# A gMLP layer then a stick-breaking attention layer with DeepNorm residuals

A Trainium2 kernel in Tile, and a series of changes to it. Each change is traced through the code, then its result is given.

The kernel keeps the transposed activations in SBUF as a high part and a low part, `xTh` and `xTl`, and forms most matrix products from three matmuls of such parts in PSUM. Weights stream in chunks through `wraw`, are split by the Scalar and Vector engines into `wspl`, and the first four contraction blocks of many products go through a seven-product scheme in `block`. Layer one builds `v`, `g` and `u` tiles, mixes `v` with the masked spatial weights, transposes the gated result and projects it into the residual tiles `rt`. Layer two makes keys, queries, values and gates four heads at a time, masks softplus scores with `diag`, sums them with triangular matmuls and weights the values. Long-lived and temporary tiles share 25 `big` slots, and the framework's dependency tracking generates all semaphores, with `order` and `issue_after` adding issue order only.

## The reference

~~~python
import jax, jax.numpy as jnp
from jax import lax
import numpy as np
D_MODEL = 2048
BATCH = 1
SEQ = 256
DEPTH = 2
N_A_LAYERS = DEPTH // 2
N_B_LAYERS = DEPTH - N_A_LAYERS
CHUNK = 128
A_EXPAND = 2
A_WIDTH = A_EXPAND * D_MODEL
A_GROUPS = 8
A_GROUP_DIM = A_WIDTH // A_GROUPS
B_HEADS = 16
B_HEAD_DIM = D_MODEL // B_HEADS
B_WIDTH = B_HEADS * B_HEAD_DIM
Q_BLOCK = 128
DN_ALPHA = (2.0 * DEPTH) ** 0.25
DN_BETA = (8.0 * DEPTH) ** -0.25
LN_EPS = 1e-5
kernel_name = "yoco_gmlp_stickbreaking_deepnorm"
def layer_norm(x, g, b):
    xf = x.astype(jnp.float32)
    mu = jnp.mean(xf, axis=-1, keepdims=True)
    xc = xf - mu
    var = jnp.mean(xc * xc, axis=-1, keepdims=True)
    y = xc * lax.rsqrt(var + LN_EPS) * g.astype(jnp.float32) + b.astype(jnp.float32)
    return y.astype(x.dtype)
def gmlp_mixer(x, w_in, b_in, vln_g, vln_b, w_s, b_s, w_out):
    bsz, seq, _ = x.shape
    h = x @ w_in + b_in
    u, v, g = jnp.split(h, 3, axis=-1)
    u = jax.nn.gelu(u)
    v = layer_norm(jax.nn.gelu(v), vln_g, vln_b)
    n_chunks = seq // CHUNK
    v = v.reshape(bsz, n_chunks, CHUNK, A_GROUPS, A_GROUP_DIM)
    causal = jnp.tril(jnp.ones((CHUNK, CHUNK), dtype=bool))
    w = jnp.where(causal[None], w_s, jnp.zeros_like(w_s))
    mixed = jnp.einsum('gts,bcsge->bctge', w, v) + b_s.T[None, None, :, :, None]
    s = u * mixed.reshape(bsz, seq, A_WIDTH)
    return (s * jax.nn.silu(g)) @ w_out
def stick_breaking_attention(q, k, v):
    seq = q.shape[2]
    scale = B_HEAD_DIM ** -0.5
    outs = []
    for blk in range(seq // Q_BLOCK):
        q0 = blk * Q_BLOCK
        kend = q0 + Q_BLOCK
        qb = q[:, :, q0:kend].astype(jnp.float32)
        kb = k[:, :, :kend].astype(jnp.float32)
        vb = v[:, :, :kend].astype(jnp.float32)
        z = jnp.einsum('bhtd,bhsd->bhts', qb, kb) * scale
        t_idx = q0 + jnp.arange(Q_BLOCK)[:, None]
        s_idx = jnp.arange(kend)[None, :]
        past = s_idx < t_idx
        log_keep = jnp.where(past, -jax.nn.softplus(z), 0.0)
        after = lax.cumsum(log_keep, axis=log_keep.ndim - 1, reverse=True) - log_keep
        log_w = jax.nn.log_sigmoid(z) + after
        wts = jnp.where(past, jnp.exp(log_w), 0.0)
        outs.append(jnp.einsum('bhts,bhsd->bhtd', wts, vb))
    return jnp.concatenate(outs, axis=2)
def stick_breaking_mixer(x, k, v, w_in, w_out):
    bsz, seq, _ = x.shape
    h = x @ w_in
    q, g = jnp.split(h, 2, axis=-1)
    q = q.reshape(bsz, seq, B_HEADS, B_HEAD_DIM).transpose(0, 2, 1, 3)
    o = stick_breaking_attention(q, k, v).astype(x.dtype)
    o = o.transpose(0, 2, 1, 3).reshape(bsz, seq, B_WIDTH)
    return (o * jax.nn.silu(g)) @ w_out
def setup_inputs(seed: int = 0) -> dict:
    key = jax.random.key(seed)
    ks = jax.random.split(key, 16)
    f32 = jnp.float32
    x = jax.random.normal(ks[0], (BATCH, SEQ, D_MODEL), f32)
    a_w_in = jax.random.normal(ks[1], (N_A_LAYERS, D_MODEL, 3 * A_WIDTH), f32) * D_MODEL ** -0.5
    a_b_in = 0.02 * jax.random.normal(ks[2], (N_A_LAYERS, 3 * A_WIDTH), f32)
    a_vln_g = 1.0 + 0.02 * jax.random.normal(ks[3], (N_A_LAYERS, A_WIDTH), f32)
    a_vln_b = 0.02 * jax.random.normal(ks[4], (N_A_LAYERS, A_WIDTH), f32)
    a_w_s = jax.random.normal(ks[5], (N_A_LAYERS, A_GROUPS, CHUNK, CHUNK), f32) * CHUNK ** -0.5
    a_b_s = 1.0 + 0.02 * jax.random.normal(ks[6], (N_A_LAYERS, A_GROUPS, CHUNK), f32)
    a_w_out = jax.random.normal(ks[7], (N_A_LAYERS, A_WIDTH, D_MODEL), f32) * (A_WIDTH ** -0.5 * DN_BETA)
    kv_w = jax.random.normal(ks[8], (D_MODEL, 2 * B_WIDTH), f32) * D_MODEL ** -0.5
    b_w_in = jax.random.normal(ks[9], (N_B_LAYERS, D_MODEL, 2 * B_WIDTH), f32) * D_MODEL ** -0.5
    b_w_out = jax.random.normal(ks[10], (N_B_LAYERS, B_WIDTH, D_MODEL), f32) * (B_WIDTH ** -0.5 * DN_BETA)
    ln_g = 1.0 + 0.02 * jax.random.normal(ks[11], (DEPTH, D_MODEL), f32)
    ln_b = 0.02 * jax.random.normal(ks[12], (DEPTH, D_MODEL), f32)
    return {"x": x, "a_w_in": a_w_in, "a_b_in": a_b_in, "a_vln_g": a_vln_g, "a_vln_b": a_vln_b,
            "a_w_s": a_w_s, "a_b_s": a_b_s, "a_w_out": a_w_out, "kv_w": kv_w,
            "b_w_in": b_w_in, "b_w_out": b_w_out, "ln_g": ln_g, "ln_b": ln_b}
def reference(x, a_w_in, a_b_in, a_vln_g, a_vln_b, a_w_s, a_b_s, a_w_out, kv_w,
              b_w_in, b_w_out, ln_g, ln_b):
    bsz, seq, _ = x.shape
    k = None
    v = None
    for layer in range(DEPTH):
        if layer < N_A_LAYERS:
            i = layer
            y = gmlp_mixer(x, a_w_in[i], a_b_in[i], a_vln_g[i], a_vln_b[i],
                           a_w_s[i], a_b_s[i], a_w_out[i])
        else:
            if layer == N_A_LAYERS:
                kv = x @ kv_w
                k, v = jnp.split(kv, 2, axis=-1)
                k = k.reshape(bsz, seq, B_HEADS, B_HEAD_DIM).transpose(0, 2, 1, 3)
                v = v.reshape(bsz, seq, B_HEADS, B_HEAD_DIM).transpose(0, 2, 1, 3)
            j = layer - N_A_LAYERS
            y = stick_breaking_mixer(x, k, v, b_w_in[j], b_w_out[j])
        x = layer_norm(DN_ALPHA * x + y, ln_g[layer], ln_b[layer])
    return x
_drawn_inputs = setup_inputs
def setup_inputs(seed=0):
    import zlib
    import numpy as np
    out = dict(_drawn_inputs(seed))
    spreads = {}
    factors = {'a_b_in': 8.0, 'a_vln_g': 8.0, 'a_vln_b': 8.0, 'a_b_s': 8.0}
    for name, (base, spread) in spreads.items():
        noise = np.random.default_rng([zlib.crc32(name.encode()), seed]).standard_normal(out[name].shape)
        drawn = base * np.exp(spread * noise) if base else spread * noise
        out[name] = __import__('jax').numpy.asarray(drawn.astype(out[name].dtype))
    for name, factor in factors.items():
        out[name] = (out[name] * factor).astype(out[name].dtype)
    return out
~~~

## The kernel

This version passes the check below.

~~~python
from contextlib import ExitStack
from itertools import zip_longest
import concourse.bass as bass
import concourse.tile as tile
from concourse import mybir
from concourse.masks import make_identity
from concourse._compat import with_exitstack
F32 = mybir.dt.float32
F32R = mybir.dt.float32r
AF = mybir.ActivationFunctionType
ALU = mybir.AluOpType
PSUM = bass.MemoryType.PSUM
P = 128
D = 2048
S = 256
NTOK = S // P
AW = 4096
G = 8
NT = 512
KD = D // P
KA = AW // P
HEADS = 16
HPT = NT // P
ALPHA = 4.0 ** 0.25
EPS = 1e-5
SCALE = float(P) ** -0.5
CK = 2
WB = 5
HPINS = {6: (0, 1)}
TAIL = 7
LAST = 3
HEAD = 7
ACT_M = (1, 3)
PINS = {4: (0, 1), 5: (2, 3)}
WARM = 5
NP = 2
def plan(nk, hooks={}):
    each = (nk - 2 * NP) // CK
    steps = ["P1", "Q5", "P2", 1, "P6", 1, "U3", "P7", 1, 1, "Q3"] + [1] * (each - 4) + [0, "Q4"] + [0] * (each - 1)
    return [x for i, s in enumerate(steps) for x in [s, *hooks.get(i, ())]]
@with_exitstack
def trunk_kernel(ctx, tc, x, xT, w_in, b_in, vln_g, vln_b, w_sT, b_sT, w_out, kv_w, bw_in, bw_out, ln_g, ln_b, ln_gT, ln_bT, out):
    nc = tc.nc
    const = ctx.enter_context(tc.tile_pool(name="const", bufs=1))
    lead = ctx.enter_context(tc.tile_pool(name="lead", bufs=1))
    wraw = ctx.enter_context(tc.tile_pool(name="wraw", bufs=6))
    wspl = ctx.enter_context(tc.tile_pool(name="wspl", bufs=WB))
    big = ctx.enter_context(tc.tile_pool(name="big", bufs=25))
    bcp = ctx.enter_context(tc.tile_pool(name="bcp", bufs=3))
    small = ctx.enter_context(tc.tile_pool(name="small", bufs=2))
    ps_acc = ctx.enter_context(tc.tile_pool(name="ps_acc", bufs=4, space=PSUM))
    ps_aux = ctx.enter_context(tc.tile_pool(name="ps_aux", bufs=4, space=PSUM))
    uid = [0]
    def nm(s):
        uid[0] += 1
        return f"{s}_{uid[0]}"
    def big_tile(shape, dt, s):
        return big.tile(shape, dt, tag="big", name=nm(s))
    def aux(s):
        return ps_aux.tile([P, NT], F32, tag="aux", name=nm(s))
    def acc_bank(s):
        return ps_acc.tile([P, NT], F32, tag="acc", name=nm(s))
    last_w = []
    def bcast(row, q=nc.gpsimd, after=None):
        t = bcp.tile([P, NT], F32, tag="bc", name=nm("bc"))
        d = q.dma_start(t, row.partition_broadcast(P))
        if after:
            order(after, d)
        return t
    def split(hi, lo, src):
        h = nc.scalar.copy(hi, src)
        return h, nc.vector.tensor_tensor(out=lo, in0=src, in1=hi.bitcast(F32), op=ALU.subtract)
    def order(*ins):
        for a, b in zip(ins, ins[1:]):
            tc.add_manual_dep(b.ins, a.ins.name,
                              mybir.DependencyInfo(mybir.DependencyClass.NoSync, mybir.DependencyReason.DATA),
                              reason="issue order")
    def mm3(acc, ah, al, bh, bl, start, stop, **kw):
        first = nc.tensor.matmul(acc, lhsT=ah, rhs=bh, start=start, stop=False, **kw)
        nc.tensor.matmul(acc, lhsT=ah, rhs=bl, start=False, stop=False, **kw)
        nc.tensor.matmul(acc, lhsT=al, rhs=bh, start=False, stop=stop, **kw)
        return first
    lead.tile([P, P // 8], F32, name="pad")
    xT2 = lead.tile([P, KD, 2, S], F32R, name="xT2")
    xTh, xTl = xT2[:, :, 0, :], xT2[:, :, 1, :]
    ident = lead.tile([P, P], F32, name="ident")
    ntri = lead.tile([P, P], F32R, name="ntri")
    nones = lead.tile([P, P], F32R, name="nones")
    make_identity(nc, ident)
    zrow = big_tile([P, 512], F32, "zrow")
    nc.vector.memset(zrow, 0.0)
    eps_t = const.tile([P, 1], F32, name="eps_t")
    nc.vector.memset(eps_t, EPS)
    lut = small.tile([P, 1], F32, tag="lut", name="lut", bufs=1)
    nc.scalar.activation(lut, eps_t, AF.Gelu_apprx_tanh)
    wz = big_tile([P, 512], F32R, "wz")
    nc.vector.tensor_copy(wz, zrow)
    warm = aux("warm")
    for i in range(WARM):
        nc.tensor.matmul(warm[:, 0:512], lhsT=wz[:, 0:P], rhs=wz, start=(i == 0), stop=(i == WARM - 1))
    def load_chunk(wv, c, col0, spill=False, ahead=None):
        r = wraw.tile([P, CK, NT], F32, tag="raw", name=nm("raw"))
        src = wv[:, c * CK : (c + 1) * CK, col0 : col0 + NT]
        if not ahead:
            last_w[:] = [nc.sync.dma_start(r, src)]
        if spill:
            wh, wl = big_tile([P, CK, NT], F32R, "wh"), big_tile([P, CK, NT], F32R, "wl")
        else:
            wh = wspl.tile([P, CK, NT], F32R, tag="wh", name=nm("wh"))
            wl = wspl.tile([P, CK, NT], F32R, tag="wl", name=nm("wl"))
        if ahead:
            steps = []
            for j in range(CK):
                x_split = ahead(j - CK)
                nc.sync.dma_start(r[:, j, :], src[:, j, :])
                steps += [split(wh[:, j, :], wl[:, j, :], r[:, j, :]), x_split]
            for engine in zip(*steps):
                order(*engine)
        else:
            split(wh, wl, r)
        return wh, wl
    def gemm(w, col0, nk, stat, evac, tail=0, head=0, ahead=None, halves=False, cuts=1, after=None):
        w_ = NT // cuts
        accs = [ps_acc.tile([P, w_ if tok else NT], F32, tag="acc", name=nm("acc")) for tok in range(NTOK)]
        wv = w.rearrange("(k p) n -> p k n", p=P)
        nch = nk // CK
        wh, wl = [None] * nch, [None] * nch
        def load(c):
            halve = halves and c == 0
            if ahead and not halve:
                ahead(c)
            wh[c], wl[c] = load_chunk(wv, c, col0, spill=nch - tail <= c < nch - WB or c < head - WB, ahead=ahead if halve else None)
        full = [(slice(0, NT), accs[0])], [(slice(0, w_), accs[1])]
        for i in range(1, cuts):
            full[1].append((slice(i * w_, (i + 1) * w_), ps_aux.tile([P, w_], F32, tag="aux", name=nm("acc"))))
        def use(c, toks, pieces=full):
            first = None
            for j in range(CK):
                k = c * CK + j
                sh, sl = stat(k)
                for tok in toks:
                    ts = slice(tok * P, (tok + 1) * P)
                    for cs, acc in pieces[tok]:
                        m = mm3(acc, sh[:, ts], sl[:, ts], wh[c][:, j, cs], wl[c][:, j, cs],
                                start=(k == 0), stop=(k == nk - 1))
                        first = first or m
            return first
        both = list(range(NTOK))
        for c in range(head):
            if c < head - WB:
                load(c)
            else:
                with tc.issue_after(after[0][0] if c < 6 else after[1][0]):
                    load(c)
            first = use(c, [0])
            for m in HPINS.get(c, ()):
                order(after[1][1][m], first)
        for c in range(head):
            use(c, [1])
        for c in range(head, nch - tail):
            load(c)
            use(c, both)
        for c in range(nch - tail, nch):
            load(c)
            use(c, [0])
        if tail:
            pins = evac(0, accs[0]) or {}
            for cs, acc in full[1]:
                for c in range(nch - tail, nch):
                    first = use(c, [1], (None, [(cs, acc)]))
                    for t in pins.get(c - (nch - tail), ()):
                        order(t, first)
                evac(1, acc, cs)
        else:
            for tok in both:
                evac(tok, accs[tok])
    kw = dict(skip_group_check=True)
    def a_forms(h, l, p):
        raw = big_tile([P, 2 * p, S], F32, "ar")
        nc.vector.tensor_tensor(out=raw, in0=h.bitcast(F32), in1=l.bitcast(F32), op=ALU.add)
        a11, a21, a12, a22 = [raw[:, k * p : (k + 1) * p, t * P : (t + 1) * P] for k in range(2) for t in range(2)]
        f = big_tile([P, 4, p, P], F32, "af")
        fh, fl = big_tile([P, 4, p, P], F32R, "afh"), big_tile([P, 4, p, P], F32R, "afl")
        for i, (a, b, op) in enumerate([(a21, a22, ALU.subtract), (f[:, 0], a11, ALU.subtract),
                                        (a11, a21, ALU.subtract), (a12, f[:, 1], ALU.add)]):
            nc.vector.tensor_tensor(out=f[:, i], in0=a, in1=b, op=op)
        split(fh, fl, f)
        return fh, fl
    def block(w, cols, nk, stat, forms, p, plan, snap, final):
        wv = w.rearrange("(k p) n -> p k n", p=P)
        b = [None] * 4
        def bank(i):
            if b[i] is None:
                b[i] = (aux if i in (1, 2) else acc_bank)("acc")
                return b[i], True
            return b[i], False
        def load(k, half):
            r = wraw.tile([P, CK, NT], F32, tag="raw", name=nm("raw"))
            nc.sync.dma_start(r[:, 0:p, :], wv[:, k : k + p, cols[half] : cols[half] + NT])
            return r[:, 0:p, :]
        def add(dst, src):
            nc.vector.tensor_tensor(out=dst, in0=dst, in1=src, op=ALU.add)
        raw = {}
        def product(i, src, a):
            wh = wspl.tile([P, CK, NT], F32R, tag="wh", name=nm("wh"))
            wl = wspl.tile([P, CK, NT], F32R, tag="wl", name=nm("wl"))
            split(wh[:, 0:p, :], wl[:, 0:p, :], src)
            acc, new = bank(i)
            for j in range(p):
                ah, al = a(j)
                mm3(acc, ah, al, wh[:, j, :], wl[:, j, :], new and j == 0, j == p - 1, **kw)
            return acc
        def quarter(k0, tok):
            def a(j):
                return tuple(t[:, tok * P : (tok + 1) * P] for t in stat(k0 + j))
            return a
        def form(i):
            return lambda j: (forms[0][:, i, j, :], forms[1][:, i, j, :])
        def P1():
            raw["x"], raw["y"], raw["z"] = load(0, 0), load(0, 1), load(p, 1)
            snap("P1", product(1, raw["x"], quarter(0, 0)))
            add(raw["x"], raw["y"])
        def Q5():
            snap("Q5", product(2, raw["x"], form(0)))
            add(raw["x"], raw["z"])
        def U3():
            add(raw["y"], raw["z"])
        def P2():
            raw["w"] = load(p, 0)
            product(0, raw["w"], quarter(p, 0))
        def P6():
            snap("P6", product(1, raw["x"], form(1)))
            add(raw["x"], raw["w"])
        def P7():
            snap("P7", product(1, raw["y"], form(2)))
        def Q3():
            product(2, raw["z"], form(3))
        def Q4():
            product(1, raw["x"], quarter(p, 1))
        steps = dict(P1=P1, Q5=Q5, P2=P2, P6=P6, U3=U3, P7=P7, Q3=Q3, Q4=Q4)
        left = {h: [2 * p + c * CK for c in range((nk - 2 * p) // CK)] for h in (0, 1)}
        def use(half, k0, wh, wl, toks):
            first = None
            for j in range(CK):
                k = k0 + j
                sh, sl = stat(k)
                for tok in toks:
                    ts = slice(tok * P, (tok + 1) * P)
                    acc, new = bank(2 * half + tok)
                    m = mm3(acc, sh[:, ts], sl[:, ts], wh[:, j, :], wl[:, j, :], new, k == nk - 1, **kw)
                    first = first or m
            return first
        for s in plan:
            if callable(s) or isinstance(s, str):
                steps.get(s, s)()
                continue
            k = left[s].pop(0)
            wh, wl = load_chunk(wv, k // CK, cols[s])
            use(s, k, wh, wl, (1, 0) if s else (0, 1))
            if not left[s]:
                for tok in range(NTOK):
                    final(tok, s, b[2 * s + tok])
    snapped = []
    def bias_block(w, cols, nk, stat, forms, p, plan, dst, then):
        def snap(name, acc):
            d = dst(*dict(P1=(0, 0), Q5=(1, 1), P6=(0, 1), P7=(1, 1))[name])
            snapped[:] = [nc.vector.tensor_tensor(out=d, in0=d, in1=acc, op=ALU.add if name in ("P1", "Q5") else ALU.subtract)]
        def final(tok, half, acc):
            d = dst(tok, half)
            nc.vector.tensor_tensor(out=d, in0=d, in1=acc, op=ALU.add)
            then(tok, half)
        block(w, cols, nk, stat, forms, p, plan, snap, final)
    def rsqrt_var(mv, s, fill=None):
        ve = small.tile([P, 1], F32, tag="ve", name=nm("ve"))
        nc.vector.tensor_scalar(out=ve, in0=mv[:, 1:2], scalar1=EPS, scalar2=None, op0=ALU.add)
        sd = small.tile([P, 1], F32, tag="sd", name=nm("sd"))
        nc.scalar.activation(sd, ve, AF.Sqrt)
        y0 = small.tile([P, 1], F32, tag="y0", name=nm("y0"))
        fillers = fill() if fill else []
        chain = [nc.vector.reciprocal(y0, sd)]
        t = small.tile([P, 1], F32, tag="nt", name=nm("nt"))
        chain.append(nc.vector.tensor_scalar(out=t, in0=y0, scalar1=y0, scalar2=ve, op0=ALU.mult, op1=ALU.mult))
        t2 = small.tile([P, 1], F32, tag="nt2", name=nm("nt2"))
        chain.append(nc.vector.tensor_scalar(out=t2, in0=t, scalar1=-0.5, scalar2=1.5, op0=ALU.mult, op1=ALU.add))
        y1 = small.tile([P, 1], F32, tag="y1", name=nm(s))
        chain.append(nc.vector.tensor_tensor(out=y1, in0=y0, in1=t2, op=ALU.mult))
        order(*[i for pair in zip_longest(fillers, chain) for i in pair if i is not None])
        return y1, chain[-1]
    def aggregate(stats, s, fill=None):
        mv = small.tile([P, 2], F32, tag="mv", name=nm("mv"))
        nc.vector.bn_aggr(mv, stats)
        return mv, *rsqrt_var(mv, s, fill and (lambda: fill(mv)))
    def ln_apply(dst, src, mv, rstd, g, b):
        nc.vector.scalar_tensor_tensor(out=dst, in0=src, scalar=mv[:, 0:1], in1=g, op0=ALU.subtract, op1=ALU.mult)
        nc.vector.scalar_tensor_tensor(out=dst, in0=dst, scalar=rstd, in1=b, op0=ALU.mult, op1=ALU.add)
    xTv = xT.rearrange("(k p) t -> p k t", p=P)
    def load_xT(a, b, q):
        xr = big_tile([P, b - a, S], F32, "xTr")
        q.dma_start(xr, xTv[:, a:b, :])
        for i in range(a, b, 2):
            e = min(i + 2, b)
            done = split(xTh[:, i:e, :], xTl[:, i:e, :], xr[:, i - a : e - a, :])
        return done
    def xstat(k):
        return xTh[:, k, :], xTl[:, k, :]
    def x_ahead(c):
        if c < 0:
            return load_xT(c + CK, c + CK + 1, nc.scalar)
        else:
            load_xT(c * CK, (c + 1) * CK, nc.sync)
    def bias_tile(s, c, q, after=None):
        t = big_tile([P, NTOK, NT], F32, s)
        for tok in range(NTOK):
            d = q.dma_start(t[:, tok, :], b_in[c : c + NT].partition_broadcast(P))
            if after:
                order(after, d)
        return t
    vt = []
    vstats = big_tile([P, NTOK, G, 6], F32, "vstats")
    for n in range(2):
        v = big_tile([P, NTOK, NT], F32, "v")
        vt.append(v)
        bias = []
        def ahead(c, n=n, bias=bias):
            if n == 0 and c < 0:
                return x_ahead(c)
            if n == 0:
                x_ahead(c)
            if c == 5:
                bias.append(bcast(b_in[AW + n * NT : AW + (n + 1) * NT], nc.sync, after=last_w[0]))
        def evac_v(tok, acc, v=v, bias=bias, n=n):
            nc.vector.tensor_tensor(out=v[:, tok, :], in0=acc, in1=bias[0], op=ALU.add)
            nc.scalar.activation(v[:, tok, :], v[:, tok, :], AF.Gelu_apprx_tanh)
            nc.vector.bn_stats(vstats[:, tok, n, :], v[:, tok, :])
        gemm(w_in, AW + n * NT, KD, xstat, evac_v, ahead=ahead, halves=n == 0)
        if n == 0:
            ahead_v = [bias_tile("v", AW + (n + i) * NT, nc.sync) for i in range(2, 4)]
            xforms = a_forms(xTh[:, 0 : 2 * NP, :], xTl[:, 0 : 2 * NP, :], NP)
    wsh = big_tile([P, G, P], F32R, "wsh")
    wsl = big_tile([P, G, P], F32R, "wsl")
    for n in range(2, G, 2):
        pair = list(ahead_v)
        vt += pair
        def next_v(n=n):
            if n + 2 < G:
                ahead_v[:] = [bias_tile("v", AW + (n + i) * NT, nc.sync, after=last_w[0]) for i in range(2, 4)]
            else:
                wsr = big_tile([P, G, P], F32, "wsr")
                order(last_w[0], nc.sync.dma_start(wsr, w_sT.rearrange("g s t -> s g t")))
                nc.gpsimd.affine_select(out=wsr, in_=wsr, pattern=[[0, G], [1, P]], base=0, channel_multiplier=-1,
                                        compare_op=ALU.is_ge, fill=0.0)
                split(wsh, wsl, wsr)
        def v_then(tok, half, pair=pair, n=n):
            d = pair[1 - half][:, tok, :]
            nc.scalar.activation(d, d, AF.Gelu_apprx_tanh)
            nc.vector.bn_stats(vstats[:, tok, n + 1 - half, :], d)
        bias_block(w_in, (AW + (n + 1) * NT, AW + n * NT), KD, xstat, xforms, NP, plan(KD, {14: [next_v]}),
                   lambda tok, half, pair=pair: pair[1 - half][:, tok, :], v_then)
    bs = const.tile([P, G], F32, name="bs")
    nc.sync.dma_start(bs, b_sT)
    vmv, vrs = [], []
    def v_stats():
        for tok in range(NTOK):
            m, r, _ = aggregate(vstats[:, tok, :, :], f"vrs{tok}")
            m2 = const.tile([P, 2], F32, name=f"vmv{tok}")
            r2 = const.tile([P, 1], F32, name=f"vrstd{tok}")
            nc.vector.tensor_copy(m2, m)
            nc.vector.tensor_copy(r2, r)
            vmv.append(m2)
            vrs.append(r2)
    zTh, zTl = [], []
    vsp = {}
    def v_norm(n):
        gam = bcast(vln_g[n * NT : (n + 1) * NT])
        bet = bcast(vln_b[n * NT : (n + 1) * NT])
        v = vt[n]
        vsp[n] = vh, vl = big_tile([P, NTOK, NT], F32R, "vh"), big_tile([P, NTOK, NT], F32R, "vl")
        with tc.issue_after(snapped[0].ins):
            for tok in range(NTOK):
                ln_apply(v[:, tok, :], v[:, tok, :], vmv[tok], vrs[tok], gam, bet)
                split(vh[:, tok, :], vl[:, tok, :], v[:, tok, :])
    def z_transpose(gt):
        zh = big_tile([P, HPT, S], F32R, "zh")
        zl = big_tile([P, HPT, S], F32R, "zl")
        zTh.append(zh)
        zTl.append(zl)
        for half in range(2):
            tp = aux("ztp")
            for kk in range(2):
                for tok in range(NTOK):
                    c = (2 * half + kk) * P
                    nc.tensor.transpose(out=tp[:, (kk * NTOK + tok) * P : (kk * NTOK + tok + 1) * P],
                                        in_=gt[:, tok, c : c + P], identity=ident)
            hs = slice(2 * half, 2 * half + 2)
            split(zh[:, hs, :], zl[:, hs, :], tp.rearrange("p (k t) -> p k t", k=2))
    zforms = []
    def z_forms():
        zforms.extend(a_forms(zTh[0], zTl[0], NP))
    after_block = []
    for n in range(G):
        cols = (2 * AW + n * NT, n * NT)
        gt, u = [bias_tile(t, c, nc.gpsimd) for t, c in zip("gu", cols)]
        def ug_then(tok, half, gt=gt, u=u, n=n):
            if half:
                vh, vl = vsp[n]
                nc.scalar.activation(u[:, tok, :], u[:, tok, :], AF.Gelu_apprx_tanh)
                mp = aux("mix")
                mm3(mp, wsh[:, n, :], wsl[:, n, :], vh[:, tok, :], vl[:, tok, :], True, True)
                nc.vector.scalar_tensor_tensor(out=u[:, tok, :], in0=mp, scalar=bs[:, n : n + 1], in1=u[:, tok, :],
                                               op0=ALU.add, op1=ALU.mult)
            else:
                nc.scalar.activation(gt[:, tok, :], gt[:, tok, :], AF.Silu)
                nc.vector.tensor_tensor(out=gt[:, tok, :], in0=gt[:, tok, :], in1=u[:, tok, :], op=ALU.mult)
        hooks = {3: after_block, 9: [v_stats] * (n == 0) + [lambda n=n: v_norm(n)], 16: [z_forms] * (n == G - 1)}
        bias_block(w_in, cols, KD, xstat, xforms, NP, plan(KD, hooks),
                   lambda tok, half, gt=gt, u=u: (gt, u)[half][:, tok, :], ug_then)
        after_block = [lambda gt=gt: z_transpose(gt)]
    def residual_gemm(w, nk, stat, forms, rt, layer, finish, fill=None, cuts=1, hooks={}):
        groups = 3 + cuts
        stats = [small.tile([P, groups, 6], F32, tag=f"st{tok}{cuts}", name=nm("st"), bufs=1) for tok in range(NTOK)]
        gb, evacs = [], []
        def load_gb():
            for m in range(4):
                cs = slice(m * NT, (m + 1) * NT)
                lt = big_tile([P, 2, NT], F32, "lgb")
                g, b = lt[:, 0, :], lt[:, 1, :]
                nc.gpsimd.dma_start(g, ln_g[layer, cs].partition_broadcast(P))
                nc.gpsimd.dma_start(b, ln_b[layer, cs].partition_broadcast(P))
                gb.append((g, b))
        def snap(name, acc, n):
            tok, half = dict(P1=(0, 0), Q5=(1, 1), P6=(0, 1), P7=(1, 1))[name]
            r = rt[n + 1 - half][:, tok, :]
            if name == "P7":
                nc.vector.tensor_tensor(out=r, in0=r, in1=acc, op=ALU.subtract)
            else:
                nc.vector.scalar_tensor_tensor(out=r, in0=r, scalar=ALPHA, in1=acc, op0=ALU.mult,
                                               op1=ALU.subtract if name == "P6" else ALU.add)
        for n in range(4):
            last = n == 3
            paired = n < 2
            def evac(tok, acc, cs=slice(0, NT), n=n, last=last, paired=paired):
                r = rt[n][:, tok, cs]
                with tc.high_priority():
                    if paired and (tok, n % 2) != (1, 1):
                        nc.vector.tensor_tensor(out=r, in0=r, in1=acc, op=ALU.add)
                    else:
                        nc.vector.scalar_tensor_tensor(out=r, in0=r, scalar=ALPHA, in1=acc, op0=ALU.mult, op1=ALU.add)
                    if last and cuts > 1 and tok == 0:
                        for i in range(cuts):
                            nc.vector.bn_stats(stats[tok][:, n + i, :], rt[n][:, tok, i * NT // cuts : (i + 1) * NT // cuts])
                    else:
                        nc.vector.bn_stats(stats[tok][:, n + cs.start * cuts // NT, :], r)
                    if last and cs.stop == NT:
                        mv, rstd, ins = aggregate(stats[tok], "lrs", fill and (lambda mv: fill(tok, mv, gb)))
                        return finish(tok, mv, rstd, gb, ins)
            if not paired:
                if last:
                    load_gb()
                gemm(w, n * NT, nk, stat, evac, tail=TAIL if last else 0, cuts=cuts if last else 1)
            elif n % 2:
                ends = evacs.pop(), evac
                block(w, (n * NT, (n - 1) * NT), nk, stat, forms, NP, plan(nk, hooks),
                      lambda name, acc, n=n: snap(name, acc, n - 1),
                      lambda tok, half, acc, ends=ends: ends[1 - half](tok, acc))
            else:
                evacs.append(evac)
        return gb
    xv = x.rearrange("(c p) n -> p c n", p=P)
    rt = []
    for n in range(4):
        r = big_tile([P, NTOK, NT], F32, "r")
        nc.gpsimd.dma_start(r, xv[:, :, n * NT : (n + 1) * NT])
        rt.append(r)
    gT = const.tile([P, KD], F32, name="gT")
    bT = const.tile([P, KD], F32, name="bT")
    nc.gpsimd.dma_start(gT, ln_gT)
    nc.gpsimd.dma_start(bT, ln_bT)
    anchor = []
    def center(tok, mv, gb, m):
        r = rt[m][:, tok, :]
        return nc.vector.scalar_tensor_tensor(out=r, in0=r, scalar=mv[:, 0:1], in1=gb[m][0], op0=ALU.subtract, op1=ALU.mult)
    def fill1(tok, mv, gb):
        return [center(tok, mv, gb, m) for m in range(1)]
    def finish1(tok, mv, rstd, gb, ins):
        last = []
        anchor.append((ins.ins, last))
        for m in range(4):
            r = rt[m][:, tok, :]
            g, b = gb[m]
            with tc.issue_after(ins.ins):
                if m in ACT_M:
                    nc.vector.tensor_scalar(out=r, in0=r, scalar1=mv[:, 0:1], scalar2=rstd, op0=ALU.subtract, op1=ALU.mult)
                else:
                    if m >= 1:
                        center(tok, mv, gb, m)
                    nc.vector.scalar_tensor_tensor(out=r, in0=r, scalar=rstd, in1=b, op0=ALU.mult, op1=ALU.add)
            tp = aux("xtp")
            for kk in range(4):
                c = slice(kk * P, (kk + 1) * P)
                t = nc.tensor.transpose(out=tp[:, c], in_=r[:, c], identity=ident)
            last.append(t)
            if m in ACT_M:
                xf = bcp.tile([P, NT], F32, tag="bc", name=nm("xf"))
                for kk in range(4):
                    c, k = slice(kk * P, (kk + 1) * P), 4 * m + kk
                    nc.scalar.activation(xf[:, c], tp[:, c], AF.Identity, scale=gT[:, k : k + 1], bias=bT[:, k : k + 1])
                tp = xf
            ks, ts = slice(4 * m, 4 * m + 4), slice(tok * P, (tok + 1) * P)
            split(xTh[:, ks, ts], xTl[:, ks, ts], tp.rearrange("p (k t) -> p k t", k=4))
        return {c: [last[m] for m in ms] for c, ms in PINS.items()}
    def zstat(k):
        return zTh[k // HPT][:, k % HPT, :], zTl[k // HPT][:, k % HPT, :]
    gb0 = residual_gemm(w_out, KA, zstat, zforms, rt, 0, finish1, fill=fill1, hooks={3: after_block})
    tri_f = bcp.tile([P, P], F32, tag="bc", name="tri_f")
    nc.vector.memset(tri_f, -1.0)
    nc.vector.tensor_copy(nones, tri_f)
    nc.gpsimd.affine_select(out=tri_f, in_=tri_f, pattern=[[-1, P]], base=0, channel_multiplier=1,
                            compare_op=ALU.is_ge, fill=0.0)
    nc.vector.tensor_copy(ntri, tri_f)
    SC = S + P
    CUMSUM = {3: 0, 5: 1}
    def padded(s):
        t = big_tile([P, 2, NT], F32R, s)
        nc.vector.tensor_copy(t[:, :, 0:P], zero)
        return t
    zero = big_tile([P, 2, P], F32, "zero")
    nc.vector.memset(zero, 0.0)
    def scratch(s, w):
        return bcp.tile([P, 2, w], F32, tag="bc", name=nm(s))
    def diag(t):
        for h in range(2):
            d = t[:, h, 0:S].rearrange("p (c w) -> p c w", w=P)
            nc.gpsimd.affine_select(out=d, in_=d, pattern=[[0, 2], [1, P]], base=-1, channel_multiplier=-1,
                                    compare_op=ALU.is_ge, fill=0.0)
    sps, wts = [], []
    def gemm_T(w, col0, pool, evac, hook=None):
        accs = [pool("acc") for _ in range(HPT)]
        wv = w.rearrange("(k p) n -> p k n", p=P)
        nch = KD // CK
        chunks = [None] * nch
        def use(c, i):
            wh, wl = chunks[c]
            first = None
            for j in range(CK):
                k = c * CK + j
                cs = slice(i * P, (i + 1) * P)
                m = nc.tensor.matmul(accs[i], lhsT=wh[:, j, cs], rhs=xT2[:, k, :, :], start=(k == 0), stop=False, **kw)
                first = first or m
                nc.tensor.matmul(accs[i][:, 0:S], lhsT=wl[:, j, cs], rhs=xTh[:, k, :], start=False, stop=(k == KD - 1), **kw)
            return first
        for c in range(nch - LAST):
            chunks[c] = load_chunk(wv, c, col0)
            first = [use(c, i) for i in range(HPT)][0]
            if hook:
                hook(c, first)
        for c in range(nch - LAST, nch):
            chunks[c] = load_chunk(wv, c, col0)
        for i in range(HPT):
            first = [use(c, i) for c in range(nch - LAST, nch)][0]
            if hook:
                hook(nch - LAST + i, first)
            t = scratch("half", S)[:, 0, :]
            nc.scalar.copy(t, accs[i][:, S : 2 * S])
            evac(i, accs[i][:, 0:S], t)
    def scores(i, qT, kT):
        (qh, ql), (kh, kl) = qT, kT
        zps = []
        sp = scratch("sp", SC)
        for hh in range(2):
            h = 2 * i + hh
            zp = aux("zp")
            mm3(zp[:, 0:S], kh[:, h, P:S], kl[:, h, P:S], qh[:, h, :], ql[:, h, :], True, False, **kw)
            mm3(zp[:, S : 2 * S], kh[:, h, 0:P], kl[:, h, 0:P], qh[:, h, :], ql[:, h, :], False, False, **kw)
            nc.scalar.activation(sp[:, hh, :], zp[:, P:NT], AF.Abs)
            zps.append(zp)
        nc.scalar.activation(sp, sp, AF.Exp, scale=-1.0)
        nc.scalar.activation(sp, sp, AF.Ln, bias=1.0)
        for hh in range(2):
            nc.vector.scalar_tensor_tensor(out=sp[:, hh, :], in0=zps[hh][:, P:NT], scalar=0.0, in1=sp[:, hh, :],
                                           op0=ALU.max, op1=ALU.add)
        diag(sp)
        return zps, sp
    def weights(zps, sp, i, after):
        sph, spl = sps
        split(sph[:, :, P:NT], spl[:, :, P:NT], sp)
        w = scratch("w", SC)
        for hh, zp in enumerate(zps):
            for s_ in (sph, spl):
                m = nc.tensor.matmul(zp[:, P:NT], lhsT=ntri, rhs=s_[:, hh, P:NT], start=False, stop=False, **kw)
                order(after, m)
            for s_ in (sph, spl):
                m = nc.tensor.matmul(zp[:, S : 2 * S], lhsT=nones, rhs=s_[:, hh, 0:S], start=False, stop=s_ is spl, **kw)
                order(after, m)
            nc.scalar.activation(w[:, hh, :], zp[:, P:NT], AF.Exp)
        diag(w)
        split(wts[i][0][:, :, P:NT], wts[i][1][:, :, P:NT], w)
    def weighted(i, v, sg, z2h, z2l):
        vh, vl = v
        wh, wl = wts[i]
        op = aux("op")
        for hh in range(2):
            h = 2 * i + hh
            hs = slice(h * P, (h + 1) * P)
            o = op[:, hh * S : (hh + 1) * S]
            mm3(o, vh[:, 0, hs], vl[:, 0, hs], wh[:, hh, S:NT], wl[:, hh, S:NT], hh == 0, False, **kw)
            mm3(o, vh[:, 1, hs], vl[:, 1, hs], wh[:, hh, 0:S], wl[:, hh, 0:S], False, hh == 1, **kw)
        z2 = scratch("z2", S)
        i2 = slice(2 * i, 2 * i + 2)
        nc.vector.tensor_tensor(out=z2, in0=op.rearrange("p (h t) -> p h t", h=2), in1=sg[:, i2, :], op=ALU.mult)
        split(z2h[:, i2, :], z2l[:, i2, :], z2)
    z2s = []
    for j in range(4):
        v = big_tile([P, NTOK, NT], F32R, "avh"), big_tile([P, NTOK, NT], F32R, "avl")
        gemm(kv_w, D + j * NT, KD, xstat, lambda tok, acc, v=v: split(v[0][:, tok, :], v[1][:, tok, :], acc),
             head=HEAD if j == 0 else 0, after=anchor)
        if j == 0:
            sps += [padded("sph"), padded("spl")]
            wts += [(padded("wth"), padded("wtl")) for _ in range(HPT // 2)]
        kT = big_tile([P, HPT, S], F32R, "kTh"), big_tile([P, HPT, S], F32R, "kTl")
        def evac_k(i, acc, t, kT=kT):
            nc.vector.tensor_tensor(out=t, in0=acc, in1=t, op=ALU.add)
            split(kT[0][:, i, :], kT[1][:, i, :], t)
        gemm_T(kv_w, j * NT, aux, evac_k)
        qT = big_tile([P, HPT, S], F32R, "qTh"), big_tile([P, HPT, S], F32R, "qTl")
        def evac_q(i, acc, t, qT=qT):
            h, l = qT[0][:, i, :], qT[1][:, i, :]
            nc.vector.tensor_tensor(out=t, in0=acc, in1=t, op=ALU.add)
            nc.scalar.mul(h, t, SCALE)
            nc.vector.scalar_tensor_tensor(out=l, in0=t, scalar=SCALE, in1=h.bitcast(F32), op0=ALU.mult, op1=ALU.subtract)
        gemm_T(bw_in, j * NT, acc_bank, evac_q)
        if j == 0:
            for m in ACT_M:
                (g, b), r = gb0[m], rt[m]
                for t, op in ((g, ALU.mult), (b, ALU.add)):
                    nc.vector.tensor_tensor(out=r, in0=r, in1=t.unsqueeze(1).to_broadcast([P, NTOK, NT]), op=op)
        pre = nc.scalar.preload_act_table_set("natural_log_exp_and_others")
        tc.keep_in_program_order(pre)
        zz = [scores(i, qT, kT) for i in range(HPT // 2)]
        def hook(c, first, zz=zz):
            if c in CUMSUM:
                weights(*zz[CUMSUM[c]], CUMSUM[c], first)
        sg = big_tile([P, HPT, S], F32, "sg")
        def evac_g(i, acc, t, sg=sg):
            nc.vector.tensor_tensor(out=t, in0=acc, in1=t, op=ALU.add)
            nc.scalar.activation(sg[:, i, :], t, AF.Silu)
        gemm_T(bw_in, D + j * NT, acc_bank, evac_g, hook)
        z2h, z2l = big_tile([P, HPT, S], F32R, "z2h"), big_tile([P, HPT, S], F32R, "z2l")
        z2s.append((z2h, z2l))
        for i in range(HPT // 2):
            weighted(i, v, sg, z2h, z2l)
        if j == 0:
            z2forms = a_forms(z2h, z2l, NP)
    def z2stat(k):
        h, l = z2s[k // HPT]
        return h[:, k % HPT, :], l[:, k % HPT, :]
    ov = out.rearrange("(c p) n -> p c n", p=P)
    def fill2(tok, mv, gb):
        return [center(tok, mv, gb, m) for m in range(3)]
    def finish2(tok, mv, rstd, gb, ins):
        steps = [ins]
        for m in range(4):
            r, b = rt[m][:, tok, :], gb[m][1]
            w_ = NT // 2 if m == 3 else NT
            for c in range(0, NT, w_):
                cs = slice(c, c + w_)
                steps.append(nc.vector.scalar_tensor_tensor(out=r[:, cs], in0=r[:, cs], scalar=rstd, in1=b[:, cs],
                                                            op0=ALU.mult, op1=ALU.add))
                nc.sync.dma_start(ov[:, tok, m * NT + c : m * NT + c + w_], r[:, cs])
            if m + 3 < 4:
                steps.append(center(tok, mv, gb, m + 3))
        order(*steps)
    residual_gemm(bw_out, KD, z2stat, z2forms, rt, 1, finish2, fill=fill2, cuts=2)
_INS = ["x", "xT", "w_in", "b_in", "vln_g", "vln_b", "w_sT", "b_sT", "w_out", "kv_w", "bw_in", "bw_out", "ln_g", "ln_b", "ln_gT", "ln_bT"]
def kernel(x, a_w_in, a_b_in, a_vln_g, a_vln_b, a_w_s, a_b_s, a_w_out, kv_w, b_w_in, b_w_out, ln_g, ln_b):
    import numpy as np
    import concourse.bacc as bacc
    from concourse.bass_utils import run_bass_kernel_spmd
    c = np.ascontiguousarray
    x = np.asarray(x)
    arrays = {
        "x": c(x[0]),
        "xT": c(x[0].T),
        "w_in": c(a_w_in[0]),
        "b_in": c(a_b_in[0]),
        "vln_g": c(a_vln_g[0]),
        "vln_b": c(a_vln_b[0]),
        "w_sT": c(np.asarray(a_w_s)[0].transpose(0, 2, 1)),
        "b_sT": c(np.asarray(a_b_s)[0].T),
        "w_out": c(a_w_out[0]),
        "kv_w": c(kv_w),
        "bw_in": c(b_w_in[0]),
        "bw_out": c(b_w_out[0]),
        "ln_g": c(ln_g),
        "ln_b": c(ln_b),
        "ln_gT": c(np.asarray(ln_g)[0].reshape(KD, P).T),
        "ln_bT": c(np.asarray(ln_b)[0].reshape(KD, P).T),
    }
    nc = bacc.Bacc("TRN2", target_bir_lowering=False, num_devices=1)
    args = [nc.dram_tensor(f"in_{n}", arrays[n].shape, mybir.dt.from_np(arrays[n].dtype), kind="ExternalInput").ap()
            for n in _INS]
    args.append(nc.dram_tensor("out_0", (S, D), F32, kind="ExternalOutput").ap())
    with tile.TileContext(nc, schedule_with_timeline_sim=True) as tc:
        trunk_kernel(tc, *args)
    r = run_bass_kernel_spmd(nc, [{f"in_{n}": arrays[n] for n in _INS}], core_ids=[0])
    return r.results[0]["out_0"].reshape(1, S, D)
~~~

## The check

Each version is built for the chip and then run in the instruction-level simulator with its race detector on. The run must end, and the outputs must be finite and agree with the reference within bounds. A version can fail by a data race (a PSUM bank conflict among them), a semaphore race, a deadlock, NaN or inf, wrong values, a read of memory that it has not written, or a refusal by the build. The simulator fills memory that was never written with NaN and refuses most reads of bytes that still belong to an earlier tile. Tile gives a tile its slot at its first write; tiles of one tag take their slots in the order in which the code first writes them, while other ready work may be reordered; a deadlock over slots is found when the kernel is built.

## Change 1, to the kernel above

This one passes the check and is taken as given; a later change starts from it.

~~~diff
--- before.py
+++ after.py
@@ -28,7 +28,6 @@
 WB = 5
 HPINS = {6: (0, 1)}
 TAIL = 7
-LAST = 3
 HEAD = 7
 ACT_M = (1, 3)
 PINS = {4: (0, 1), 5: (2, 3)}
@@ -334,28 +333,23 @@
             nc.vector.bn_stats(vstats[:, tok, n, :], v[:, tok, :])
         gemm(w_in, AW + n * NT, KD, xstat, evac_v, ahead=ahead, halves=n == 0)
         if n == 0:
-            ahead_v = [bias_tile("v", AW + (n + i) * NT, nc.sync) for i in range(2, 4)]
             xforms = a_forms(xTh[:, 0 : 2 * NP, :], xTl[:, 0 : 2 * NP, :], NP)
-    wsh = big_tile([P, G, P], F32R, "wsh")
-    wsl = big_tile([P, G, P], F32R, "wsl")
     for n in range(2, G, 2):
-        pair = list(ahead_v)
+        pair = [bias_tile("v", AW + (n + i) * NT, nc.sync) for i in range(2)]
         vt += pair
-        def next_v(n=n):
-            if n + 2 < G:
-                ahead_v[:] = [bias_tile("v", AW + (n + i) * NT, nc.sync, after=last_w[0]) for i in range(2, 4)]
-            else:
-                wsr = big_tile([P, G, P], F32, "wsr")
-                order(last_w[0], nc.sync.dma_start(wsr, w_sT.rearrange("g s t -> s g t")))
-                nc.gpsimd.affine_select(out=wsr, in_=wsr, pattern=[[0, G], [1, P]], base=0, channel_multiplier=-1,
-                                        compare_op=ALU.is_ge, fill=0.0)
-                split(wsh, wsl, wsr)
         def v_then(tok, half, pair=pair, n=n):
             d = pair[1 - half][:, tok, :]
             nc.scalar.activation(d, d, AF.Gelu_apprx_tanh)
             nc.vector.bn_stats(vstats[:, tok, n + 1 - half, :], d)
-        bias_block(w_in, (AW + (n + 1) * NT, AW + n * NT), KD, xstat, xforms, NP, plan(KD, {14: [next_v]}),
+        bias_block(w_in, (AW + (n + 1) * NT, AW + n * NT), KD, xstat, xforms, NP, plan(KD),
                    lambda tok, half, pair=pair: pair[1 - half][:, tok, :], v_then)
+    wsh = big_tile([P, G, P], F32R, "wsh")
+    wsl = big_tile([P, G, P], F32R, "wsl")
+    wsr = big_tile([P, G, P], F32, "wsr")
+    nc.sync.dma_start(wsr, w_sT.rearrange("g s t -> s g t"))
+    nc.gpsimd.affine_select(out=wsr, in_=wsr, pattern=[[0, G], [1, P]], base=0, channel_multiplier=-1,
+                            compare_op=ALU.is_ge, fill=0.0)
+    split(wsh, wsl, wsr)
     bs = const.tile([P, G], F32, name="bs")
     nc.sync.dma_start(bs, b_sT)
     vmv, vrs = [], []
@@ -533,35 +527,24 @@
             nc.gpsimd.affine_select(out=d, in_=d, pattern=[[0, 2], [1, P]], base=-1, channel_multiplier=-1,
                                     compare_op=ALU.is_ge, fill=0.0)
     sps, wts = [], []
-    def gemm_T(w, col0, pool, evac, hook=None):
-        accs = [pool("acc") for _ in range(HPT)]
+    def gemm_T(w, col0, evac, hook=None):
+        accs = [ps_acc.tile([P, NT], F32, tag="acc", name=nm("acc")) for _ in range(2)]
         wv = w.rearrange("(k p) n -> p k n", p=P)
-        nch = KD // CK
-        chunks = [None] * nch
-        def use(c, i):
-            wh, wl = chunks[c]
+        for c in range(KD // CK):
+            wh, wl = load_chunk(wv, c, col0)
             first = None
-            for j in range(CK):
-                k = c * CK + j
-                cs = slice(i * P, (i + 1) * P)
-                m = nc.tensor.matmul(accs[i], lhsT=wh[:, j, cs], rhs=xT2[:, k, :, :], start=(k == 0), stop=False, **kw)
-                first = first or m
-                nc.tensor.matmul(accs[i][:, 0:S], lhsT=wl[:, j, cs], rhs=xTh[:, k, :], start=False, stop=(k == KD - 1), **kw)
-            return first
-        for c in range(nch - LAST):
-            chunks[c] = load_chunk(wv, c, col0)
-            first = [use(c, i) for i in range(HPT)][0]
+            for i in range(HPT):
+                o = accs[i // 2][:, (i % 2) * S : (i % 2 + 1) * S]
+                for j in range(CK):
+                    k = c * CK + j
+                    cs = slice(i * P, (i + 1) * P)
+                    m = mm3(o, wh[:, j, cs], wl[:, j, cs], xTh[:, k, :], xTl[:, k, :],
+                            start=(k == 0 and i % 2 == 0), stop=(k == KD - 1), **kw)
+                    first = first or m
             if hook:
                 hook(c, first)
-        for c in range(nch - LAST, nch):
-            chunks[c] = load_chunk(wv, c, col0)
-        for i in range(HPT):
-            first = [use(c, i) for c in range(nch - LAST, nch)][0]
-            if hook:
-                hook(nch - LAST + i, first)
-            t = scratch("half", S)[:, 0, :]
-            nc.scalar.copy(t, accs[i][:, S : 2 * S])
-            evac(i, accs[i][:, 0:S], t)
+        for i in range(2):
+            evac(slice(2 * i, 2 * i + 2), accs[i].rearrange("p (h t) -> p h t", h=2))
     def scores(i, qT, kT):
         (qh, ql), (kh, kl) = qT, kT
         zps = []
@@ -617,17 +600,13 @@
             sps += [padded("sph"), padded("spl")]
             wts += [(padded("wth"), padded("wtl")) for _ in range(HPT // 2)]
         kT = big_tile([P, HPT, S], F32R, "kTh"), big_tile([P, HPT, S], F32R, "kTl")
-        def evac_k(i, acc, t, kT=kT):
-            nc.vector.tensor_tensor(out=t, in0=acc, in1=t, op=ALU.add)
-            split(kT[0][:, i, :], kT[1][:, i, :], t)
-        gemm_T(kv_w, j * NT, aux, evac_k)
+        gemm_T(kv_w, j * NT, lambda i, acc, kT=kT: split(kT[0][:, i, :], kT[1][:, i, :], acc))
         qT = big_tile([P, HPT, S], F32R, "qTh"), big_tile([P, HPT, S], F32R, "qTl")
-        def evac_q(i, acc, t, qT=qT):
+        def evac_q(i, acc, qT=qT):
             h, l = qT[0][:, i, :], qT[1][:, i, :]
-            nc.vector.tensor_tensor(out=t, in0=acc, in1=t, op=ALU.add)
-            nc.scalar.mul(h, t, SCALE)
-            nc.vector.scalar_tensor_tensor(out=l, in0=t, scalar=SCALE, in1=h.bitcast(F32), op0=ALU.mult, op1=ALU.subtract)
-        gemm_T(bw_in, j * NT, acc_bank, evac_q)
+            nc.scalar.mul(h, acc, SCALE)
+            nc.vector.scalar_tensor_tensor(out=l, in0=acc, scalar=SCALE, in1=h.bitcast(F32), op0=ALU.mult, op1=ALU.subtract)
+        gemm_T(bw_in, j * NT, evac_q)
         if j == 0:
             for m in ACT_M:
                 (g, b), r = gb0[m], rt[m]
@@ -640,10 +619,7 @@
             if c in CUMSUM:
                 weights(*zz[CUMSUM[c]], CUMSUM[c], first)
         sg = big_tile([P, HPT, S], F32, "sg")
-        def evac_g(i, acc, t, sg=sg):
-            nc.vector.tensor_tensor(out=t, in0=acc, in1=t, op=ALU.add)
-            nc.scalar.activation(sg[:, i, :], t, AF.Silu)
-        gemm_T(bw_in, D + j * NT, acc_bank, evac_g, hook)
+        gemm_T(bw_in, D + j * NT, lambda i, acc, sg=sg: nc.scalar.activation(sg[:, i, :], acc, AF.Silu), hook)
         z2h, z2l = big_tile([P, HPT, S], F32R, "z2h"), big_tile([P, HPT, S], F32R, "z2l")
         z2s.append((z2h, z2l))
         for i in range(HPT // 2):
~~~

## Change 2, to the kernel above

~~~diff
--- before.py
+++ after.py
@@ -354,8 +354,15 @@
             d = pair[1 - half][:, tok, :]
             nc.scalar.activation(d, d, AF.Gelu_apprx_tanh)
             nc.vector.bn_stats(vstats[:, tok, n + 1 - half, :], d)
-        bias_block(w_in, (AW + (n + 1) * NT, AW + n * NT), KD, xstat, xforms, NP, plan(KD, {14: [next_v]}),
+        bias_block(w_in, (AW + (n + 1) * NT, AW + n * NT), KD, xstat, xforms, NP, plan(KD),
                    lambda tok, half, pair=pair: pair[1 - half][:, tok, :], v_then)
+    wsh = big_tile([P, G, P], F32R, "wsh")
+    wsl = big_tile([P, G, P], F32R, "wsl")
+    wsr = big_tile([P, G, P], F32, "wsr")
+    nc.sync.dma_start(wsr, w_sT.rearrange("g s t -> s g t"))
+    nc.gpsimd.affine_select(out=wsr, in_=wsr, pattern=[[0, G], [1, P]], base=0, channel_multiplier=-1,
+                            compare_op=ALU.is_ge, fill=0.0)
+    split(wsh, wsl, wsr)
     bs = const.tile([P, G], F32, name="bs")
     nc.sync.dma_start(bs, b_sT)
     vmv, vrs = [], []
@@ -556,9 +563,8 @@
         for c in range(nch - LAST, nch):
             chunks[c] = load_chunk(wv, c, col0)
         for i in range(HPT):
-            first = [use(c, i) for c in range(nch - LAST, nch)][0]
-            if hook:
-                hook(nch - LAST + i, first)
+            for c in range(nch - LAST, nch):
+                use(c, i)
             t = scratch("half", S)[:, 0, :]
             nc.scalar.copy(t, accs[i][:, S : 2 * S])
             evac(i, accs[i][:, 0:S], t)
~~~

The change stops passing `next_v` to `plan`, loads `wsh` and `wsl` after the `v` loop, and removes the `hook` call from the last loop of `gemm_T`. Two things are to be checked: whether each pass's `pair` holds its own tiles with that pass's bias from `b_in`, and whether every index in `CUMSUM` still reaches `weights` before `weighted` reads `wts`.

`ahead_v` is filled once, in the `n == 0` branch, and only `next_v` refills it. With `plan(KD)` no step calls `next_v`, so the passes at `n` = 2, 4 and 6 copy the same two tiles into `pair`. The pass at 4 adds its accumulators to activated values of the pass at 2, not to its own columns of `b_in`. These values are wrong, but they are written, so this fault could show only when finished outputs are compared.

`CUMSUM` is `{3: 0, 5: 1}`, with `nch` = 8 and `LAST` = 3. The first loop of `gemm_T` calls `hook` for `c` = 0 to 4, which reaches index 3 alone. Index 5 came from `nch - LAST + i` in the last loop, where the call is gone, so `weights` never runs for `i` = 1.

Of `wts[1]` only columns 0 to 127 are written, by `padded`. At `j` = 0 `weighted` reads `wh[:, hh, S:NT]`, columns 256 to 511 of that `wth`, whose bytes still belong to the `big` slot's earlier tile. The read is refused in mid-run, before any comparison.

Verdict: it reads memory that it has not written, or goes out of bounds.

Result: the version read memory that it had not written, or went out of bounds.

~~~text
RuntimeError: Attempt to read data for sbuf tensor wth_1108_5879 (id: 1026) accessed memory that's potentially conflicting with
  - zh_704_3699 (line 58, id: 651)
~~~

## Change 3, on top of change 1

This one passes the check and is taken as given; later changes start from it.

~~~diff
--- before.py
+++ after.py
@@ -307,12 +307,10 @@
             return load_xT(c + CK, c + CK + 1, nc.scalar)
         else:
             load_xT(c * CK, (c + 1) * CK, nc.sync)
-    def bias_tile(s, c, q, after=None):
+    def bias_tile(s, c, q):
         t = big_tile([P, NTOK, NT], F32, s)
         for tok in range(NTOK):
-            d = q.dma_start(t[:, tok, :], b_in[c : c + NT].partition_broadcast(P))
-            if after:
-                order(after, d)
+            q.dma_start(t[:, tok, :], b_in[c : c + NT].partition_broadcast(P))
         return t
     vt = []
     vstats = big_tile([P, NTOK, G, 6], F32, "vstats")
~~~

## Change 4, on top of change 3

~~~diff
--- before.py
+++ after.py
@@ -80,8 +80,8 @@
         nc.tensor.matmul(acc, lhsT=al, rhs=bh, start=False, stop=stop, **kw)
         return first
     lead.tile([P, P // 8], F32, name="pad")
-    xT2 = lead.tile([P, KD, 2, S], F32R, name="xT2")
-    xTh, xTl = xT2[:, :, 0, :], xT2[:, :, 1, :]
+    xTh = lead.tile([P, KD, S], F32R, name="xTh")
+    xTl = lead.tile([P, KD, S], F32R, name="xTl")
     ident = lead.tile([P, P], F32, name="ident")
     ntri = lead.tile([P, P], F32R, name="ntri")
     nones = lead.tile([P, P], F32R, name="nones")
@@ -411,14 +411,6 @@
         groups = 3 + cuts
         stats = [small.tile([P, groups, 6], F32, tag=f"st{tok}{cuts}", name=nm("st"), bufs=1) for tok in range(NTOK)]
         gb, evacs = [], []
-        def load_gb():
-            for m in range(4):
-                cs = slice(m * NT, (m + 1) * NT)
-                lt = big_tile([P, 2, NT], F32, "lgb")
-                g, b = lt[:, 0, :], lt[:, 1, :]
-                nc.gpsimd.dma_start(g, ln_g[layer, cs].partition_broadcast(P))
-                nc.gpsimd.dma_start(b, ln_b[layer, cs].partition_broadcast(P))
-                gb.append((g, b))
         def snap(name, acc, n):
             tok, half = dict(P1=(0, 0), Q5=(1, 1), P6=(0, 1), P7=(1, 1))[name]
             r = rt[n + 1 - half][:, tok, :]
@@ -429,7 +421,7 @@
                                                op1=ALU.subtract if name == "P6" else ALU.add)
         for n in range(4):
             last = n == 3
-            paired = n < 2
+            paired = n < 2 or cuts == 1
             def evac(tok, acc, cs=slice(0, NT), n=n, last=last, paired=paired):
                 r = rt[n][:, tok, cs]
                 with tc.high_priority():
@@ -445,9 +437,15 @@
                     if last and cs.stop == NT:
                         mv, rstd, ins = aggregate(stats[tok], "lrs", fill and (lambda mv: fill(tok, mv, gb)))
                         return finish(tok, mv, rstd, gb, ins)
+            if last:
+                for m in range(4):
+                    cs = slice(m * NT, (m + 1) * NT)
+                    lt = big_tile([P, 2, NT], F32, "lgb")
+                    g, b = lt[:, 0, :], lt[:, 1, :]
+                    nc.gpsimd.dma_start(g, ln_g[layer, cs].partition_broadcast(P))
+                    nc.gpsimd.dma_start(b, ln_b[layer, cs].partition_broadcast(P))
+                    gb.append((g, b))
             if not paired:
-                if last:
-                    load_gb()
                 gemm(w, n * NT, nk, stat, evac, tail=TAIL if last else 0, cuts=cuts if last else 1)
             elif n % 2:
                 ends = evacs.pop(), evac
~~~

The change splits `xT2` into `xTh` and `xTl`, runs all four column tiles of the first `residual_gemm` through `block`, and loads the `lgb` tiles before the last one. Two things are to be checked: whether the 25 `big` slots can serve the `lgb` tiles in write order without deadlock, and whether `zTh` and `zTl` keep the entries `zstat` indexes when each `plan` receives `after_block`.

When the `lgb` loads are written at `n` = 3, the live `big` tiles are 16 `zh`/`zl`, `afh` and `afl` of `zforms`, 4 `r` tiles and the last `gt`, which the second `block` transposes again: 23 of 25. Two `lgb` tiles take the free slots. The repeated transposes need only `gt` and two `aux` banks beside `b[1]` and `b[2]`, four of four, so `gt` comes free for the third. `Q3` is the last reader of `zforms`; its two slots serve the fourth `lgb` and the extra `zh`. `Q4` is the last reader of `zTh[0]` and `zTl[0]`, which serves the extra `zl`. No matmul up to `Q4` reads any of these six new tiles, so no circle closes.

`zstat` indexes `k // HPT`, at most 31 // 4 = 7. The first `plan` appends entry 7 long before `k` = 28 is used. The second appends entry 8, which nothing indexes, and entries 0 to 7 stay. `snap` applies `ALPHA` to three quadrants and `evac` to the fourth, `(1, 1)`, so each residual is scaled once.

Verdict: it passes the check.

Result: the version passed the check.

## Change 5, on top of change 3

~~~diff
--- before.py
+++ after.py
@@ -80,8 +80,8 @@
         nc.tensor.matmul(acc, lhsT=al, rhs=bh, start=False, stop=stop, **kw)
         return first
     lead.tile([P, P // 8], F32, name="pad")
-    xT2 = lead.tile([P, KD, 2, S], F32R, name="xT2")
-    xTh, xTl = xT2[:, :, 0, :], xT2[:, :, 1, :]
+    xTh = lead.tile([P, KD, S], F32R, name="xTh")
+    xTl = lead.tile([P, KD, S], F32R, name="xTl")
     ident = lead.tile([P, P], F32, name="ident")
     ntri = lead.tile([P, P], F32R, name="ntri")
     nones = lead.tile([P, P], F32R, name="nones")
@@ -331,10 +331,22 @@
             nc.vector.bn_stats(vstats[:, tok, n, :], v[:, tok, :])
         gemm(w_in, AW + n * NT, KD, xstat, evac_v, ahead=ahead, halves=n == 0)
         if n == 0:
+            ahead_v = [bias_tile("v", AW + (n + i) * NT, nc.sync) for i in range(2, 4)]
             xforms = a_forms(xTh[:, 0 : 2 * NP, :], xTl[:, 0 : 2 * NP, :], NP)
+    wsh = big_tile([P, G, P], F32R, "wsh")
+    wsl = big_tile([P, G, P], F32R, "wsl")
     for n in range(2, G, 2):
-        pair = [bias_tile("v", AW + (n + i) * NT, nc.sync) for i in range(2)]
+        pair = list(ahead_v)
         vt += pair
+        def next_v(n=n):
+            if n + 2 < G:
+                ahead_v[:] = [bias_tile("v", AW + (n + i) * NT, nc.sync, after=last_w[0]) for i in range(2, 4)]
+            else:
+                wsr = big_tile([P, G, P], F32, "wsr")
+                order(last_w[0], nc.sync.dma_start(wsr, w_sT.rearrange("g s t -> s g t")))
+                nc.gpsimd.affine_select(out=wsr, in_=wsr, pattern=[[0, G], [1, P]], base=0, channel_multiplier=-1,
+                                        compare_op=ALU.is_ge, fill=0.0)
+                split(wsh, wsl, wsr)
         def v_then(tok, half, pair=pair, n=n):
             d = pair[1 - half][:, tok, :]
             nc.scalar.activation(d, d, AF.Gelu_apprx_tanh)
~~~

The change splits `xT2` into `xTh` and `xTl`, takes each `pair` from `ahead_v`, and defines `next_v` to refill `ahead_v` and load `wsr`. Two things are to be checked: whether `ahead_v` holds newly loaded bias tiles for each pass of the `v` loop, and whether the `wsh` and `wsl` that `ug_then` reads are the tiles the spatial weights were split into.

`ahead_v` is filled once, in the `n == 0` branch, with bias tiles for column blocks 2 and 3. Only `next_v` refills it, and the `bias_block` call still passes `plan(KD)` without hooks, so `next_v` never runs. For the same reason its `after=` keyword, which `bias_tile` does not take, is never met. The passes at `n` = 2, 4 and 6 all put the same two tiles into `pair` and `vt`. At `n` = 4 the `snap` and `final` additions use `in0=d` on tiles that hold the Gelu output of blocks 2 and 3, and the biases of blocks 4 to 7 are never loaded.

`bn_stats` feeds those values into `vstats`, and `v_norm` then normalises one tile in place for groups 2, 4 and 6, and the other for 3, 5 and 7. Tracked dependencies order all of this and every byte read is written, so the fault is one of values.

The first `wsh` and `wsl` are never written, but both names are bound again after the loop to the tiles that `split(wsh, wsl, wsr)` fills. `ug_then` looks them up later and reads the filled ones. The spatial weights are right; the `v` they mix is not.

Verdict: it gives wrong values.

Result: the version gave wrong values.

~~~text
output 0 (1, 256, 2048): relative error 1.276e+00 (under 2e-2 is asked for); farthest at (0, 143, 1888): -5.150265216827393 for 1.772020697593689
~~~
